# A change to a kernel

A Trainium2 kernel in raw Bass. Each change is traced through the code before it is run; then its result is given, and at the end why.

## The inputs

From the reference program:

~~~python
D_MODEL = 1024
BATCH = 1
SEQ = 256
DEPTH = 2
HEAD_DIM = 64
N_DIFF_HEADS = 4
DIFF_V_DIM = 2 * HEAD_DIM
DIFF_QK = N_DIFF_HEADS * 2 * HEAD_DIM
DIFF_WIDTH = N_DIFF_HEADS * DIFF_V_DIM
N_FOX_HEADS = 8
FOX_WIDTH = N_FOX_HEADS * HEAD_DIM
N_BUCKETS = 32
MAX_DISTANCE = 128
Q_BLOCK = 128
N_KEYS = 128
N_EXPERTS = N_KEYS * N_KEYS
PEER_HEADS = 8
PEER_TOPK = 16
PEER_QDIM = 256
PEER_HALF = PEER_QDIM // 2
TOKEN_BLOCK = 128
EPS = 1e-6
IN_SIZES = (DIFF_QK, DIFF_QK, DIFF_WIDTH, FOX_WIDTH, FOX_WIDTH, FOX_WIDTH, N_FOX_HEADS, D_MODEL, D_MODEL)
IN_WIDTH = sum(IN_SIZES)
N_META = 16
BLOCK = 128
MLA_HEADS = 4
Q_LORA = 256
KV_LORA = 256
QK_NOPE = 128
QK_ROPE = 64
QK_HEAD = QK_NOPE + QK_ROPE
V_HEAD = 128
MLA_WIDTH = MLA_HEADS * V_HEAD
RET_HEADS = 4
RET_HEAD = 128
RET_WIDTH = RET_HEADS * RET_HEAD
MIX_WIDTH = MLA_WIDTH + RET_WIDTH
IN_SIZES_2 = (Q_LORA, KV_LORA, QK_ROPE, RET_WIDTH, RET_WIDTH, RET_WIDTH, RET_WIDTH)
N_IN = sum(IN_SIZES_2)
ROPE_BASE = 10000.0
def setup_inputs(seed=0):
    out = dict(first_inputs(seed))
    for name, value in second_inputs(seed + 1).items():
        if name != "x":
            out[name + "_2"] = value
    return out
def setup_inputs(seed=0):
    import zlib
    import numpy as np
    out = dict(_drawn_inputs(seed))
    spreads = {}
    factors = {'norm2_g': 4.837,
     'q_a_norm_g_2': 6.656,
     'kv_a_norm_g_2': 2.85,
     'q_norm_g_2': 6.089,
     'k_norm_g_2': 6.881,
     'mla_out_norm_g_2': 3.222,
     'ret_norm_g_2': 5.749,
     'ret_norm_b_2': 5.63,
     'ffn_norm_g_2': 3.385}
    for name, (base, spread) in spreads.items():
        noise = np.random.default_rng([zlib.crc32(name.encode()), seed]).standard_normal(out[name].shape)
        drawn = base * np.exp(spread * noise) if base else spread * noise
        out[name] = __import__('jax').numpy.asarray(drawn.astype(out[name].dtype))
    for name, factor in factors.items():
        out[name] = (out[name] * factor).astype(out[name].dtype)
    return out
~~~

## The kernel

This version passes the check below. Parts that the changes do not touch are left out, as marked.

~~~python
import math
from contextlib import ExitStack
import numpy as np
import concourse.bass as bass
from concourse import mybir
ALU = mybir.AluOpType
ACT = mybir.ActivationFunctionType
AX = mybir.AxisListType
F32 = mybir.dt.float32
U32 = mybir.dt.uint32
P = 128
D = 1024
# ... lines 13 to 20 left out
DH = 4
FH = 8
MAPS = 2 * DH + FH
BUCKETS = 32
MAX_DIST = 128
PH = 8
TOPK = 16
NEXP = 128 * 128
SLOTS = PH * TOPK
RANKS = [(0, 1, 16), (1, 1, 8), (2, 1, 5), (3, 1, 4), (4, 1, 3), (5, 3, 2), (8, 8, 1)]
CAND = sum(n * m for _, n, m in RANKS)
MH = 4
RH = 4
QKH = 192
DFF = 2816
FC = DFF // P
# ... lines 37 to 42 stand in the diff
PAIRS = PH // 2
PART = 2 * TOPK
GROUPS = PART // GB
BANKS = 4
C1_N1, C1_N2, C1_SUB, C1_LAM, C1_BF, C1_LI, C1_FF, C1_KEY = 0, 8, 16, 17, 273, 274, 276, 340
# ... lines 48 to 54 stand in the diff
GROUPS_A = (["st1", "dq", "bc1", "dk", "dv", "fq", "fk", "ff", "fv"] + [f"gate{t}" for t in range(4)]
            + ["fo0", "dst", "fo1", "dbc", "do0", "do1", "out0", "out1", "wq0", "st2", "s0", "hn0", "hn1"]
            + ["wq1", "wq2", "s1", "wq3", "s2", "s3"])
NG = len(GROUPS_A)
GA = {n: i for i, n in enumerate(GROUPS_A)}
FREED = {"bc1": ("a_h", KC + 1), "dbc": ("a_y", 1), "fo0": ("a_fo", 1), "fo1": ("a_fo", 2),
         "do0": ("a_do", 1), "do1": ("a_do", 2), "out0": ("a_x", 1), "out1": ("a_x", 2)}
EVACS = [n for n in GROUPS_A if n not in FREED]
FREED.update({n: ("a_evac", i + 1) for i, n in enumerate(EVACS)})
PER_TILE = {"a_pj": NG, "a_evac": len(EVACS), "a_sq": 5, "a_s": MAPS, "a_t": DH + FH, "a_o": DH + FH, "a_e": MAPS,
            "a_pt": DH + FH, "a_or": DH + FH, "a_misc": 2, "a_h": KC + 1, "a_xr": 4, "a_sr": MAPS, "a_p": MAPS, "a_y": 3,
# ... lines 66 to 72 stand in the diff
DENSE = (0, 1, 5, 6, 7, 21, 22, 25, 30)
def summed(q):
    return SUMMED[q // GROUPS_TILE] + (q // GROUPS_TILE < UNITS - 1 and (q - 1) % GROUPS_TILE in DENSE)
PE_ROWS = [GB - summed(q) for q in range(UNITS * GROUPS_TILE)]
DIAG_SLOTS = max(PE_ROWS)
def pe_rows(n):
    return sum(PE_ROWS[:n])
def summed_rows(n):
    return GB * n - pe_rows(n)
def rows_used(n):
    return pe_rows(n) + (n - 1) // GROUPS_TILE
SLOT = ([0, 1, 2, 3, 4, 5, 6, 7] + [8 + i // 2 for i in range(MAPS + 2)]
        + [17, 18, 19, 20, 21, 22, 23, 24] + [25, 26, 28, 30])
STEPS_A = len(SLOT)
UNIT = {2 * h + 1: h for h in range(DH)} | {2 * DH + h: DH + h for h in range(FH)}
T0 = META + P
LATE = 4
# ... lines 90 to 114 left out
def per_unit(name, t, l):
    first, meta = int(l == 0), int(t == 0)
    return {"b_evac": len(EVACS2[t, l]), "b_sq": len(squares2(l)), "b_r": len(roots2(l)), "b_sk": 1, "b_gq": 1, "b_f": KC * first, "b_m": first, "b_bc": 1, "b_kp": 1, "b_xr": KC, "b_raw": 2,
# ... lines 118 to 136 left out
TILE_ORDER2 = [0, 5, 1, 2, 3, 4] + list(range(6, TILES2))
TILE_LAST2 = {t: (["cqB", "v" if t else "vm", "rqB", "rkB", "rv" if t else "rvm", "rgB", "outB", "outD"]
                  + [f"u{j}" for j in range(FC // 2)] + [f"dn{c}" for c in range(KC)]) for t in range(2)}
TILE_COLS2 = [TILE] * 5 + [3584] + [TILE] * 13 + [FC * P] * 8
# ... lines 141 to 166 left out
def program(nc, x_in, meta_in, ws, c1_in, c2_in, fin_g, rel, k1_in, k2_in, eu, ev, out):
    with ExitStack() as ctx:
        def sem(name):
            return ctx.enter_context(nc.semaphore(name))
# ... lines 171 to 173 left out
            def sb(name, shape, dt=F32):
                return stack.enter_context(nc.sbuf_tensor(name, shape, dt))
# ... lines 176 to 184 left out
        used = {}
        def region(stack, name):
            base = tensors(stack)
            used[name] = 0
            def sb(n, shape, dt=F32):
                used[name] += math.prod(shape[1:])
                return base(n, shape, dt)
            return sb
        sb = tensors(ctx)
        wring = sb("wring", [P, 2, TILE])
        xT = sb("xT", [P, KC, T2])
        fing = sb("fing", [P, KC])
        kst = sb("kst", [P, K_OH])
        ones = sb("ones", [P, 1])
# ... lines 199 to 210 stand in the diff
            lam = sb("lam", [P, 8])
            hA = sb("hA", [P, KC, P])
            sqA = hA
            gate = sb("gate", [P, 16, P])
            qT = gate
            qm = sb("qm", [P, KC, P])
            dqT, fqT, mgT = qm[:, 0:4, :], qm[:, 4:8, :], qm
            dkT, fkT = sb("dkT", [P, 4, SEQ]), sb("fkT", [P, 4, SEQ])
            dv, fv = sb("dv", [P, 2, 512]), sb("fv", [P, 2, 512])
            ydT, yfT = sb("ydT", [P, 4, P]), sb("yfT", [P, 4, P])
            logit_exp = sb("logit_exp", [P, 4, SEQ])
            nl, ex = logit_exp[:, 0:2, :], logit_exp[:, 2:4, :]
            foT = logit_exp[:, :, :].rearrange("p a n -> p (a n)").rearrange("p (c t) -> p c t", c=KC)
            raw = foT
            prob = sb("prob", [P, 4, SEQ])
            pr, pt = prob[:, 0:2, :], prob[:, 2:4, :]
# ... lines 227 to 233 stand in the diff
        k2st = sb("k2st", [P, NK2])
        kn0 = [sb(f"kn0_{l}", [P, MH, T0]) for l in range(DEPTH)]
        kr0 = [sb(f"kr0_{l}", [64, MH, T0]) for l in range(DEPTH)]
        rk0 = [sb(f"rk0_{l}", [P, RH, T0]) for l in range(DEPTH)]
        v0, rv0 = ([sb(f"{n}0_{l}", [P, 512]) for l in range(DEPTH)] for n in ("v", "rv"))
        vm, rvm = ([sb(f"{n}m_{l}", [META, 512]) for l in range(DEPTH)] for n in ("v", "rv"))
        hB = sb("hB", [P, KC, T0])
        stb = sb("stb", [P, 176])
        gq = sb("gq", [P, 2])
        rgb = sb("rgb", [P, 8])
        with ExitStack() as ffn:
            sf = tensors(ffn)
# ... lines 246 to 250 left out
        rq = sb("rq", [P, RH, T0])
        qn, qr = sb("qn", [P, MH, T0]), sb("qr", [64, MH, T0])
        yT = sb("yT", [P, KC, T0])
        sqc, sqq, sqk, sqm = rq, yT[:, 0:4, :], yT[:, 4:8, :], qn
        soft = sb("soft", [P, 6 * T0 + 4 * P + 2 * T0 + 2 * P])
        bcs = sb("bcs", [P, T0])
        soft0, turned0 = soft[:, 0:6 * T0], soft[:, 6 * T0:]
        sqx = xr = part(soft, 0, KC, T0)
        gs = part(soft, KC * T0, 2, T0)
        nl0, ex0, pr0 = (part(soft0, 2 * T0 * i, 2, T0) for i in range(3))
        rot = soft0[:, 0:4 * T0].rearrange("p (h t) -> p h t", h=4)
        pt0, rp0 = part(turned0, 0, 2, 2 * P), part(turned0, 4 * P, 2, T0 + P)
        sqr = part(turned0, 0, 4, T0)
# ... lines 264 to 270 stand in the diff
        with ExitStack() as gather_stage:
            sb = tensors(gather_stage)
            urow = sb("urow", [P, UB, D])
            vrow = sb("vrow", [P, UB, D])
            diag = sb("diag", [P, 2 * DIAG_SLOTS, P])
            acc = sb("acc", [P, D])
            h2n = sb("h2n", [P, 2, D])
            sil0, rot0 = part(h2n[:, 0, :], 0, RH, T0), part(h2n[:, 0, :], RH * T0, 2, T0)
            sq2_0 = part(h2n[:, 0, :], 0, KC, P)
            keys = sb("keys", [P, PAIRS, 512])
            eqw = sb("eqw", [P, TOPK * CAND])
            eq = part(eqw, 0, TOPK, CAND)
            work, junk = part(eqw, 0, 4, P), part(eqw, 512, 128)
# ... lines 284 to 291 left out
            gvec = urow[0:DH, 1, 0:384]
            toeplitz = urow[:, 2, :].rearrange("p (h n) -> p h n", h=DH)
        with ExitStack() as late:
            sb = tensors(late)
            wlate = sb("wlate", [P, LATE, TILE])
# ... lines 297 to 303 left out
        ring = [wring[:, 0, :], wring[:, 1, :], w3[:]]
        PA = [bank("pa0"), bank("pa1")]
        EA = [bank("ea0"), bank("ea1")]
        S = [bank("s0"), bank("s1")]
        PT = bank("ptb")
        O = bank("ob")
        A = {n: sem(n) for n in PER_TILE}
        B = {n: sem(n) for n in PER_UNIT}
        b_step, b_cols = sem("b_step"), sem("b_cols")
        a_step, a_lam, a_lexp, a_cols = sem("a_step"), sem("a_lam"), sem("a_lexp"), sem("a_cols")
        u_free, v_free = sem("u_free"), sem("v_free")
        gelu_done, gate_exp, e_acc = sem("gelu_done"), sem("gate_exp"), sem("e_acc")
        diag_done, e_step, e_gmax, e_idx, e_key, e_x = (sem(n) for n in (
            "diag_done", "e_step", "e_gmax", "e_idx", "e_key", "e_x"))
# ... lines 318 to 323 stand in the diff
        scratch_out, scratch_in, out_full = sem("scratch_out"), sem("scratch_in"), sem("out_full")
        def window_order(lead, attend, experts, layer2):
            for s in attend(0):
                yield
            e = experts()
            for k in range(lead * TURN):
                next(e)
                yield
            for w in range(1, UNITS):
                a, step = attend(w), 0
                for slot in range(PAIRS * GROUPS):
                    for k in range(TURN):
                        next(e)
                        yield
                    while step < len(SLOT) and SLOT[step] <= slot:
# ... lines 339 to 350 left out
        def tokens_of(tt):
            return slice(META + tt * P, META + (tt + 1) * P)
        class Tile:
            def __init__(self, u):
                self.u, self.l, self.tt = u, u // 2, u % 2
            def at(self, name, k):
                return self.u * PER_TILE[name] + k
            def wait(self, eng, name, k):
                eng.wait_ge(A[name], self.at(name, k))
            def inc(self, ins, name):
                ins.then_inc(A[name], 1)
            def filled(self, eng, group):
                self.wait(eng, "a_pj", GA[group] + 1)
# ... lines 364 to 366 left out
            def bank(self, group):
                return PA[(self.u * NG + GA[group]) % 2]
        class Unit:
            def __init__(self, v):
# ... lines 371 to 374 left out
                self.main = slice(0, P) if self.t else slice(META, T0)
                self.x = slice(T0, T2) if self.t else slice(0, T0)
# ... lines 377 to 389 left out
            def filled(self, eng, group):
                eng.wait_ge(A["a_pj"], UNITS * NG + self.q(group) + 1)
# ... lines 392 to 394 left out
            def bank(self, group):
                return (PA + EA)[self.q(group) % RING2]
            def squared(self, eng, name):
                self.wait(eng, "b_sq", squares2(self.l).index(name) + 1)
            def rooted(self, eng, name):
                self.wait(eng, "b_r", roots2(self.l).index(name) + 1)
            def s_use(self, name):
                return S_USES[self.t].index(name)
            def check(self, names):
                for n in names:
                    if self.made.get(n, 0) != per_unit(n, self.t, self.l):
                        print("COUNT", self.v, n, self.made.get(n, 0), "declared", per_unit(n, self.t, self.l))
# ... lines 407 to 418 stand in the diff
        scratch = nc.dram_tensor("bias_scratch", [DH, 384], F32, kind="Internal")
        block = ctx.enter_context(nc.Block())
        @block.sync
# ... lines 422 to 440 stand in the diff
                    sp.wait_ge(e_x, 2 * UNITS)
                else:
                    sp.wait_ge(A["a_pj"], layer2_taken(n - LATE - 2))
                w, full, _ = layer2_slot(n)
                i = TILE_ORDER2[n % TILES2]
                c = TILE_COLS2[i]
                sp.dma_start(w[:, 0:c], ws[DEPTH * TILES1 + n // TILES2 % DEPTH * TILES2 + i, :, 0:c]).then_inc(full, 16)
            for t in range(2):
                for k in range(0, KC, KC // 2):
                    sp.wait_ge(B["b_x"], Unit(2 * t + 1).at("b_x", 4 + k + KC // 2))
                    sp.dma_start(out[:, k:k + KC // 2, t * P:(t + 1) * P], xT[:, k:k + KC // 2, tokens_of(t)]).then_inc(out_full, 16)
            sp.wait_ge(out_full, 64)
        @block.tensor
        def _(pe):
            def attend(u):
                T = Tile(u)
                l, tt = T.l, T.tt
                n = (tt + 1) * P
# ... lines 459 to 465 stand in the diff
                    q = u * NG + GA[name] - 2
                    if q >= 0:
                        name_, k = FREED[GROUPS_A[q % NG]]
                        pe.wait_ge(A[name_], q // NG * PER_TILE[name_] + k)
                    return T.bank(name)
                def column_sums(name, squares, after, summed):
                    b = group(name)
                    for c, (s, o) in enumerate(squares):
                        if c in after:
                            T.wait(pe, "a_sq", after[c])
                        m = pe.matmul(b[:, o * P:(o + 1) * P], s, ones[:, 0:1].to_broadcast([P, P]), start=not summed or c == 0,
                                      stop=not summed or c == len(squares) - 1)
                    T.inc(m, "a_pj")
                def spread(name, at, k, r):
# ... lines 480 to 484 left out
                    T.inc(m, "a_pj")
                def features(name, w, c0, act, kcs, arriving=None):
                    b = group(name)
                    for c in range(4):
                        for k in range(kcs):
                            if c == 0 and arriving and k in arriving[1]:
                                T.wait(pe, arriving[0], arriving[1][k])
                            m = pe.matmul(b[:, c * P:(c + 1) * P], w[:, k, (c0 + c) * P:(c0 + c + 1) * P], act[:, k, :],
                                          start=k == 0, stop=k == kcs - 1)
                    T.inc(m, "a_pj")
                def tokens(name, w):
# ... lines 496 to 498 left out
                    T.inc(m, "a_pj")
                def scores(i):
                    fo = i >= 2 * DH
# ... lines 502 to 506 left out
                    if i == 2 * DH:
# ... lines 508 to 511 left out
                    j = i - 2 * DH if fo else i
                    q, k = (fqT, fkT) if fo else (dqT, dkT)
                    r = slice(64 * (j % 2), 64 * (j % 2) + 64)
                    o = S[i % 2][:, 0:n]
                    m = pe.matmul(o, q[r, j // 2, :], k[r, j // 2, 0:n], start=True, stop=not fo)
                    if fo:
                        pe.matmul(o, foxc[:, tt * P:(tt + 1) * P], ident[0:FH, j:j + 1].to_broadcast([FH, n]),
# ... lines 519 to 521 left out
                def turn(v, i):
# ... lines 523 to 525 left out
                    for c in range(tt + 1):
                        m = pe.transpose(PT[:, c * P:(c + 1) * P], pr[:, v % 2, c * P:(c + 1) * P], ident)
                    T.inc(m, "a_t")
                def values(v):
# ... lines 530 to 534 left out
                    x, c = (dv, v) if v < DH else (fv, (v - DH) // 2)
                    for t in range(tt + 1):
                        m = pe.matmul(O[:, 0:P], x[:, t, c * P:(c + 1) * P], pt[:, v % 2, t * P:(t + 1) * P],
                                      start=t == 0, stop=t == tt)
# ... lines 539 to 541 left out
                if u == 0:
                    pe.wait_ge(const_full, 48)
                    pe.matmul(PT[0:DH, 0:384], relb[:], onehot, start=True, stop=True).then_inc(setup_pe, 1)
# ... lines 545 to 559 left out
                T.inc(m, "a_pj")
                yield
                tokens("fv", weights(5, KC))
                if u == 0:
                    pe.wait_ge(scratch_in, 16)
                    for h in range(DH):
# ... lines 566 to 569 left out
                for i in range(MAPS + 2):
                    if i < MAPS:
# ... lines 572 to 578 left out
                        if i % 4 == 3:
                            T.inc(m, "a_pj")
                    if i - 1 in UNIT:
                        turn(UNIT[i - 1], i - 1)
# ... lines 583 to 586 left out
                T.wait(pe, "a_or", DH + FH)
                features("fo0", w, 0, yfT, 4)
                column_sums("dst", [(sqA[:, h, :], h) for h in range(DH)], {0: 3}, False)
                yield
                features("fo1", w, 4, yfT, 4)
                spread("dbc", 10, DH, 2)
# ... lines 593 to 603 left out
                def key_scores(t):
# ... lines 605 to 609 left out
                    T.inc(m, "a_pj")
# ... lines 611 to 616 left out
                for hf in range(2):
# ... lines 618 to 620 left out
                    T.inc(m, "a_pj")
# ... lines 622 to 631 left out
            def experts():
                for q in range(UNITS * GROUPS_TILE):
                    u, g = divmod(q, GROUPS_TILE)
# ... lines 635 to 657 left out
                pe.wait_ge(e_acc, summed_rows(UNITS * GROUPS_TILE))
# ... lines 659 to 663 left out
            def layer2(v):
# ... lines 665 to 668 left out
                def weights(i, kcs, width=TILE):
                    w, full, n = layer2_slot(v * TILES2 + i)
                    pe.wait_ge(full, n)
                    return w[:, 0:width].rearrange("p (k n) -> p k n", k=kcs)
                def group(name):
# ... lines 674 to 677 left out
                    elif q == -RING2:
                        Tile(UNITS - 1).evacuated(pe, GROUPS_A[NG - 1])
                    elif q == 2 - RING2:
                        pe.wait_ge(e_x, 2 * (UNITS - 1))
                    return U.bank(name)
                def done(m):
                    m.then_inc(A["a_pj"], 1)
                def rows(x, k, r=slice(0, P)):
# ... lines 686 to 706 left out
                def features(name, w, cs, act, kcs, m=P, arriving=None):
                    b = group(name)
                    for i, c in enumerate(cs):
                        for k in range(kcs):
                            if i == 0 and arriving and k in arriving[1]:
                                U.wait(pe, arriving[0], arriving[1][k])
                            x = pe.matmul(b[0:m, i * T:(i + 1) * T], w[:, k, c:c + m], act[:, k, 0:T], start=k == 0,
                                          stop=k == kcs - 1)
                    done(x)
                def tokens(name, w, c, act, kcs, r, m):
                    b = group(name)
                    for k in range(kcs):
                        x = pe.matmul(b[0:m, :], act[:, k, r], w[:, k, c:c + 512], start=k == 0, stop=k == kcs - 1)
# ... lines 720 to 761 left out
                def turn(h):
# ... lines 763 to 767 left out
                def values(h):
                    U.wait(pe, "b_pt", TURNS2[t].index(f"m{h}") + 1)
                    o = o_part(f"m{h}")
                    e = slice(h * P, (h + 1) * P)
# ... lines 772 to 789 left out
                def ret_sums(h):
# ... lines 791 to 794 left out
                    e = slice(h * P, (h + 1) * P)
# ... lines 796 to 802 left out
                def head_sums(name, parts, n):
                    b = group(name)
                    at = 0
                    for s in range(U.c):
                        for h in range(4):
                            for i, (x, sq_) in enumerate(parts):
                                if s == 0 and h == 0 and sq_:
                                    U.squared(pe, sq_)
                                m = pe.matmul(b[:, at * n:(at + 1) * n], rows(x, h, slice(0, x.shape[0]))[s],
# ... lines 812 to 815 left out
                def query_sums(b):
# ... lines 817 to 819 left out
                    for s in range(U.c):
                        for h in range(4):
                            pe.matmul(b[:, at * n:(at + 1) * n], rows(sqq, h)[s], ones[:].to_broadcast([P, n]), start=True, stop=False)
                            yield
                            pe.matmul(b[:, at * n:(at + 1) * n], rows(sqr, h, slice(0, 64))[s], ones[0:64, :].to_broadcast([64, n]), start=False, stop=True)
                            yield
                            at += 1
                def key_sums(b):
# ... lines 828 to 830 left out
                    for s in range(U.c):
                        pe.matmul(b[:, at * n:(at + 1) * n], sqp[:, main if s == 0 else slice(0, P)], ones[0:64, :].to_broadcast([64, n]), start=True, stop=True)
# ... lines 833 to 882 left out
                if not t:
                    tokens("vm", wkv, 512, cq[:, 2:4, :], 2, slice(0, META), META)
# ... lines 885 to 926 left out
                turn(0)
                scores(2)
                if not t:
                    tokens("rvm", w, 0, hB, KC, slice(0, META), META)
# ... lines 931 to 933 left out
                turn(1)
# ... lines 935 to 938 left out
                turn(2)
# ... lines 940 to 944 left out
                turn(3)
# ... lines 946 to 1003 left out
                for c in range(KC):
                    w = weights(8 + FC // 2 + c, FC, FC * P)
                    first = ("b_act", {k: k // 2 + 1 for k in range(FC)}) if c == 0 else None
                    features(f"dn{c}", w, (0,), actT, FC, P, first)
# ... lines 1008 to 1015 left out
        def _(act):
            def attend(u):
                T = Tile(u)
                l, tt = T.l, T.tt
                n = (tt + 1) * P
                tx, own = tokens_of(tt), slice(tt * P, (tt + 1) * P)
# ... lines 1022 to 1029 left out
                def deviation(name):
                    T.filled(act, name)
                    b = T.bank(name)
                    act.activation(st[:, 1:2], b[:, 0:1], ACT.Identity, scale=1.0 / D, bias=eps[:, 0:1])
                    T.inc(act.activation(st[:, 0:1], b[:, 0:1], ACT.Sqrt, scale=1.0 / D, bias=eps[:, 0:1]), "a_evac")
                def exps(i):
# ... lines 1036 to 1038 left out
                    T.inc(act.activation(ex[:, i % 2, 0:n], nl[:, i % 2, 0:n], ACT.Exp, scale=-1.0,
                                         bias=nmax[:, i % 2, 0:1], accum_out=esum[:, i % 2, 0:1]), "a_e")
# ... lines 1041 to 1045 left out
                def outputs(v):
                    T.wait(act, "a_o", v + 1)
                    if v < DH:
                        i = act.activation(ydT[:, v, :], O[:, 0:P], ACT.Copy)
                    else:
                        r = slice(64 * (v % 2), 64 * (v % 2) + 64)
                        i = act.activation(yfT[r, (v - DH) // 2, :], O[r, 0:P], ACT.Copy)
# ... lines 1053 to 1060 left out
                if u == 0:
                    act.wait_ge(setup_pe, 1)
                    act.activation(gvec, PT[0:DH, 0:384], ACT.Copy).then_inc(setup_act, 1)
# ... lines 1064 to 1069 left out
                out("dv", dv[:, tt, :])
# ... lines 1071 to 1075 left out
                T.inc(act.activation(fox[:, 0, :], T.bank("ff")[0:FH, 0:P], ACT.Identity, bias=cols[0:FH, C1_BF:C1_BF + 1]),
                      "a_evac")
                if tt == 0:
# ... lines 1079 to 1083 left out
                T.inc(act.activation(fox[:, 4, :], fox[:, 3, :], ACT.Ln, bias=eps[0:FH, 1:2]), "a_misc")
                yield
                out("fv", fv[:, tt, :])
# ... lines 1087 to 1100 left out
                T.wait(act, "a_or", DH)
                T.inc(act.activation(sqA[:, 0:DH, :], ydT[:], ACT.Square), "a_sq")
                T.filled(act, "dst")
                T.inc(act.activation(st[:, 6:6 + DH], first_columns(T.bank("dst"), 0, DH, P), ACT.Sqrt, scale=1.0 / P, bias=eps[:, 0:1]),
# ... lines 1105 to 1143 left out
                if u == UNITS - 1:
# ... lines 1145 to 1163 left out
            def layer2(v):
# ... lines 1165 to 1176 left out
                def deviation(name, k, first=False):
                    U.filled(act, name)
                    b = U.bank(name)
                    if first:
                        U.inc(act.activation(stb[:, 16:17], b[:, k * P:k * P + 1], ACT.Identity, scale=EPS / D, bias=eps[:, 3:4]), "b_m")
                        U.wait(act, "b_m", 1)
                        act.activation(stb[:, 155:156], b[:, 0:1], ACT.Identity, scale=1.0 / D, bias=stb[:, 16:17])
                        act.activation(stb[:, 152:153], b[:, 0:1], ACT.Sqrt, scale=1.0 / D, bias=stb[:, 16:17])
                    r = slice(1, k + 1) if first else slice(0, k)
                    act.activation(stb[:, 155 + r.start:155 + r.stop], first_columns(b, r.start, r.stop, P), ACT.Identity, scale=1.0 / D, bias=eps[:, 0:1])
                    U.inc(act.activation(stb[:, 152 + r.start:152 + r.stop], first_columns(b, r.start, r.stop, P), ACT.Sqrt, scale=1.0 / D, bias=eps[:, 0:1]),
                          "b_evac")
                def exps(h):
# ... lines 1190 to 1192 left out
                    U.inc(act.activation(ex[:, h % 2, 0:n], nl[:, h % 2, 0:n], ACT.Exp, scale=stb[:, 40 + h:41 + h],
                                         bias=stb[:, 122 + h % 2:123 + h % 2], accum_out=stb[:, 126 + h % 2:127 + h % 2]), "b_e")
# ... lines 1195 to 1251 left out
                for s in range(c):
                    act.activation(stb[:, 18 + s:19 + s], b[:, (c + s) * P:(c + s) * P + 1], ACT.Sqrt, scale=1.0 / 256, bias=stb[:, 172 + s:173 + s])
                    m = act.activation(stb[:, 16 + s:17 + s], b[:, s * P:s * P + 1], ACT.Identity, scale=EPS / 256, bias=stb[:, 174 + s:175 + s])
# ... lines 1255 to 1276 left out
                for s in range(c):
                    act.activation(stb[:, 24 + 4 * s:28 + 4 * s], first_columns(b, 4 * s, 4 * s + 4, wide(9 * c)), ACT.Sqrt, scale=1.0 / QKH,
                                   bias=stb[:, 16 + s:17 + s])
                copy("sqk", stb[:, 48:48 + 5 * c], first_columns(b, 4 * c, 9 * c, wide(9 * c)))
                U.rooted(act, "q")
                U.inc(act.activation(stb[:, 66:66 + 4 * c], stb[:, 58:58 + 4 * c], ACT.Sqrt, scale=1.0 / QKH, bias=eps[:, 0:1]),
# ... lines 1283 to 1319 left out
                U.inc(act.activation(stb[:, 90:90 + 4 * c], first_columns(U.bank("sm"), 0, 4 * c, wide(4 * c)), ACT.Sqrt, scale=1.0 / P, bias=eps[:, 0:1]),
# ... lines 1321 to 1325 left out
                for s in range(c):
                    m = act.activation(stb[:, 106 + 4 * s:110 + 4 * s], first_columns(U.bank("sr"), 4 * s, 4 * s + 4, wide(4 * c)), ACT.Sqrt, scale=1.0 / P,
                                       bias=stb[:, 172 + s:173 + s])
# ... lines 1329 to 1356 left out
            act.dma_start(onehot, k1_in[0:BUCKETS, K_OH:NK1]).then_inc(const_full, 16)
            act.dma_start(relb[:], rel).then_inc(const_full, 16)
            act.dma_start(kst[:], k1_in[:, 0:K_OH]).then_inc(const_full, 16)
# ... lines 1360 to 1364 left out
        def _(dve):
# ... lines 1366 to 1368 left out
            def step(ins):
                ins.then_inc(a_step, 1)
                settled["a"] += 1
            def settle():
                dve.wait_ge(a_step, settled["a"])
            def estep(ins):
                ins.then_inc(e_step, 1)
                settled["e"] += 1
            def esettle():
                dve.wait_ge(e_step, settled["e"])
            def attend(u):
                T = Tile(u)
# ... lines 1381 to 1387 stand in the diff
                    step(dve.reciprocal(st[:, 2:3], st[:, 0:1]))
                    settle()
                    step(stt(st[:, 3:4], st[:, 1:2], -0.5, st[:, 2:3], ALU.mult, ALU.mult))
                    settle()
                    step(tt_(st[:, 4:5], st[:, 3:4], st[:, 2:3], ALU.mult))
                    settle()
                    T.inc(stt(st[:, 5:6], st[:, 4:5], 1.5, st[:, 2:3], ALU.add, ALU.mult), "a_r")
                def norm(group, gain):
                    T.filled(dve, group)
                    for c in range(KC):
                        T.inc(stt(hA[:, c, :], xT[:, c, tx], cols[:, gain + c:gain + c + 1], T.bank(group)[:, 0:P],
                                  ALU.mult, ALU.mult), "a_h")
# ... lines 1400 to 1402 left out
                def logits(i):
# ... lines 1404 to 1406 left out
                    b = bias[:, i // 2, keyed] if i < 2 * DH else mask[:, keyed]
                    T.inc(dve.tensor_tensor_reduce(out=nl[:, i % 2, 0:n], in0=S[i % 2][:, 0:n], in1=b, scale=-1.0,
                                                   scalar=BIG, op0=ALU.add, op1=ALU.min,
                                                   accum_out=nmax[:, i % 2, 0:1]), "a_sr")
                def probs(i):
# ... lines 1412 to 1415 left out
                    if i < 2 * DH and i % 2:
                        step(dve.tensor_scalar(erec[:, p, 0:1], erec[:, p, 0:1], lam[:, 5:6], None, ALU.mult))
                        settle()
                        m = stt(pr[:, v % 2, 0:n], ex[:, p, 0:n], erec[:, p, 0:1], pr[:, v % 2, 0:n], ALU.mult, ALU.add)
# ... lines 1420 to 1424 left out
                if tt == 0:
                    dve.wait_ge(a_cols, 16 * (l + 1))
                    for a in range(2):
                        o = C1_LAM + 128 * a
                        m = dve.tensor_tensor_reduce(out=junk[:, 64 * a:64 * a + 64], in0=cols[:, o:o + 64],
                                                     in1=cols[:, o + 64:o + 128], scale=1.0, scalar=0.0, op0=ALU.mult,
                                                     op1=ALU.add, accum_out=lam[:, a:a + 1])
# ... lines 1432 to 1453 left out
                T.inc(stt(fox[:, 2, :], fox[:, 1, :], -2.0, fox[:, 0, :], ALU.mult, ALU.add), "a_z")
                if tt == 0:
                    dve.wait_ge(a_lexp, l + 1)
                    step(tt_(lam[:, 4:5], lam[:, 3:4], lam[:, 2:3], ALU.subtract))
                    settle()
                    tt_(lam[:, 5:6], lam[:, 4:5], cols[:, C1_LI:C1_LI + 1], ALU.subtract)
                    step(tt_(lam[:, 6:7], cols[:, C1_SUB:C1_SUB + 1], cols[:, C1_LI + 1:C1_LI + 2], ALU.mult))
                T.wait(dve, "a_misc", 2)
                step(tt_(fox[:, 4, :], fox[:, 1, :], fox[:, 4, :], ALU.subtract))
                settle()
                T.inc(dve.tensor_tensor_scan(foxc[:, own], eps[0:FH, 1:2].to_broadcast([FH, P]), fox[:, 4, :],
                                             foxc[:, P - 1:P] if tt else 0.0, ALU.mult, ALU.add), "a_c")
                yield
                if u == 0:
                    dve.wait_ge(const_full, 48)
                    dve.tensor_scalar(nsel[:], kst[0:FH, K_ID:K_ID + FH], -1.0, None, ALU.mult)
# ... lines 1470 to 1478 stand in the diff
                for i in range(MAPS + 2):
                    if i < MAPS:
                        logits(i)
                    if 1 <= i <= MAPS:
                        probs(i - 1)
                    yield
                T.evacuated(dve, "dst")
                T.inc(dve.reciprocal(st[:, 10:10 + DH], st[:, 6:6 + DH]), "a_r")
                T.filled(dve, "fo0")
                T.inc(stt(flat(foT[:, 0:4, :]), flat(gate[:, 8:12, :]), 1.0, T.bank("fo0")[:], ALU.add, ALU.mult), "a_fo")
                yield
                T.filled(dve, "fo1")
                T.inc(stt(flat(foT[:, 4:8, :]), flat(gate[:, 12:16, :]), 1.0, T.bank("fo1")[:], ALU.add, ALU.mult), "a_fo")
# ... lines 1492 to 1495 left out
                for hf in range(2):
                    c = slice(4 * hf, 4 * hf + 4)
                    T.filled(dve, f"do{hf}")
                    T.inc(stt(flat(mgT[:, c, :]), flat(gate[:, c, :]), 1.0, T.bank(f"do{hf}")[:], ALU.add, ALU.mult), "a_do")
                    T.wait(dve, "a_do", hf + 1)
                    T.inc(tt_(mgT[:, c, :], mgT[:, c, :], foT[:, c, :], ALU.add), "a_y")
                yield
                for hf in range(2):
                    x = xT[:, 4 * hf:4 * hf + 4, tx]
                    T.filled(dve, f"out{hf}")
                    T.inc(stt(x, T.bank(f"out{hf}")[:].rearrange("p (c t) -> p c t", c=4), 0.5, x, ALU.mult, ALU.add), "a_x")
# ... lines 1507 to 1538 left out
            def best_keys(k, h0=0, h1=2):
                u, t = divmod(k, PAIRS)
# ... lines 1541 to 1550 left out
            def best_pairs(k, h0=0, h1=2):
                t4 = lambda x: x[:, :, :].rearrange("p (h a) k -> p h a k", a=2)[:, h0:h1]
                n = h1 - h0
                dve.tensor_scalar(t4(topf)[:, :, 0, :], t4(topi)[:, :, 0, :], 128.0, float(NEXP * (k // (2 * PAIRS))),
                                  ALU.mult, ALU.add)
                estep(dve.tensor_copy(t4(topf)[:, :, 1, :], t4(topi)[:, :, 1, :]))
                esettle()
                for dst, src in ((cnd, topv), (cidx, topf)):
                    off = 0
                    for i0, ni, nj in RANKS:
                        m = tt_(dst[:, h0:h1, off:off + ni * nj].rearrange("p h (a b) -> p h a b", a=ni),
                                t4(src)[:, :, 0, i0:i0 + ni].unsqueeze(3).to_broadcast([P, n, ni, nj]),
                                t4(src)[:, :, 1, 0:nj].unsqueeze(2).to_broadcast([P, n, ni, nj]), ALU.add)
# ... lines 1564 to 1568 left out
            def best_experts(k, h0=0, h1=2):
# ... lines 1570 to 1574 left out
                for h in range(h0, h1):
# ... lines 1576 to 1580 left out
                    estep(dve.tensor_reduce(idxf[:, TOPK * h:TOPK * h + TOPK], eq, AX.X, ALU.add))
                    esettle()
                chosen = slice(TOPK * h0, TOPK * h1)
                dve.tensor_scalar(idx[:, k % 2, chosen], idxf[:, chosen], 0.0, None, ALU.add).then_inc(e_idx, 1)
            def pair_gates(k):
                dve.wait_ge(gate_exp, k + 1)
                estep(dve.tensor_reduce(gsum[:, 0, :], gexp[:], AX.X, ALU.add))
# ... lines 1588 to 1593 left out
            def expert_sum(u):
                dve.wait_ge(v_free, pe_rows((u + 1) * GROUPS_TILE) + u + 1)
                for hf in range(2):
                    x = xT[:, 4 * hf:4 * hf + 4, tokens_of(u % 2)]
                    total = (S if u == UNITS - 1 else EA)[hf]
                    tt_(x, x, total[:].rearrange("p (c t) -> p c t", c=4), ALU.add).then_inc(e_x, 1)
            def sum_rows(q, first, last):
                for i in range(PE_ROWS[q], GB)[first:last]:
# ... lines 1602 to 1610 left out
                    else:
                        m = stt(acc[:], vrow[:, b, :], w, acc[:], ALU.mult, ALU.add)
                    m.then_inc(e_acc, 1)
            def experts():
                for q in range(TURNS_E * GROUPS):
                    k, g = divmod(q, GROUPS)
# ... lines 1617 to 1619 left out
                    for i in range(GB):
                        b = GB * (g % 2) + i
                        dve.wait_ge(u_full[b], 16 * (q // 2 + 1))
                        dve.tensor_tensor_reduce(out=urow[:, b, :], in0=urow[:, b, :], in1=h2n[:, u % 2, :],
                                                 scale=1.0, scalar=0.0, op0=ALU.mult, op1=ALU.add,
# ... lines 1625 to 1657 left out
                expert_sum(UNITS - 1)
                yield
            def layer2(v):
# ... lines 1661 to 1674 left out
                def root(group, k):
# ... lines 1676 to 1686 left out
                    U.inc(stt(stb[:, 167:167 + k], b, 1.5, r, ALU.add, ALU.mult), "b_r")
# ... lines 1688 to 1692 left out
                def rotate(name, dst, p, k):
# ... lines 1694 to 1701 left out
                    U.inc(tt_(d, d, tmp, ALU.add), "b_rr")
                def turn64(dst, src, k):
# ... lines 1704 to 1709 left out
                    return tt_(dst, dst, tmp, ALU.add)
                def centered(name, dst, m, k):
                    U.filled(dve, name)
                    b = U.bank(name)[0:m, :].rearrange("p (h e) -> p h e", h=RH)
                    bstep(dve.tensor_reduce(stb[0:m, 130:134], b, AX.X, ALU.add))
# ... lines 1715 to 1718 left out
                    U.inc(stt(dst.rearrange("p (h e) -> p h e", h=RH), b, square,
                              stb[0:m, 134:138].unsqueeze(2).to_broadcast([m, RH, P]), ALU.mult, ALU.add), "b_rv")
# ... lines 1721 to 1724 left out
                def logits(h):
# ... lines 1726 to 1728 left out
                    U.inc(dve.tensor_tensor_reduce(out=nl[:, h % 2, 0:n], in0=b[:, 0:n], in1=mask2[:, T2 - n:T2], scale=-1.0,
                                                   scalar=BIG, op0=ALU.add, op1=ALU.min,
# ... lines 1731 to 1755 left out
                def meta_logits():
# ... lines 1757 to 1760 left out
                    U.inc(tt_(x, b, mask2[0:META, T0:T0 + META].unsqueeze(1).to_broadcast([META, MH, META]), ALU.add), "b_sr")
# ... lines 1762 to 1767 left out
                def meta_probs():
# ... lines 1769 to 1772 left out
                    bstep(dve.tensor_reduce(mcol[:, 1, :], x, AX.X, ALU.add))
# ... lines 1774 to 1782 left out
                def gated(p):
                    U.wait(dve, "b_rt", p + 1)
                    s = sil[:, 2 * p:2 * p + 2, 0:T]
                    bstep(stt(s, s, 1.0, (rot1 if t else rot0)[:, :, 0:T], ALU.add, ALU.mult))
                if l == 0:
# ... lines 1788 to 1791 left out
                    else:
                        dve.wait_ge(meta_full, 32)
                        Tile(UNITS - 1).evacuated(dve, "s3")
                        Tile(UNITS - 1).filled(dve, "s3")
# ... lines 1796 to 1841 left out
                for s in range(c):
                    at = 48 + 4 * c + s
                    m = stt(stb[:, 58 + 4 * s:62 + 4 * s], stb[:, 48 + 4 * s:52 + 4 * s], stb[:, 22 + s:23 + s],
                            stb[:, at:at + 1].to_broadcast([P, 4]), ALU.mult, ALU.add)
# ... lines 1846 to 1905 left out
                for h in range(RH):
# ... lines 1907 to 1911 left out
                    U.inc(stt(x, x, rgb[:, 4 + h:5 + h], sil[:, h, 0:T], ALU.add, ALU.mult), "b_y")
                yield
                for i in range(4):
# ... lines 1915 to 1917 left out
                    U.inc(tt_(x, x, two(U.bank(name)), ALU.add), "b_x")
# ... lines 1919 to 1931 left out
                for j in range(FC // 2):
                    g = gt[:, j % 2, :, 0:T]
                    U.wait(dve, "b_gt", j + 1)
                    if j == 0:
                        U.wait(dve, "b_raw", 1)
                        U.inc(stt(g, g, 1.0, gs[:, :, 0:T], ALU.add, ALU.mult), "b_g")
# ... lines 1938 to 1942 left out
                    else:
                        U.filled(dve, f"g{j}")
                        U.inc(stt(g, g, 1.0, two(U.bank(f"g{j}")), ALU.add, ALU.mult), "b_g")
# ... lines 1946 to 1950 left out
                for i in range(KC):
                    U.filled(dve, f"dn{i}")
                    x = xT[:, i, U.x]
                    U.inc(stt(x, U.bank(f"dn{i}")[:, 0:T], 0.5, x, ALU.mult, ALU.add), "b_x")
# ... lines 1955 to 1973 left out
        def _(pool):
# ... lines 1975 to 1978 left out
            pool.dma_start(toeplitz, bass.AP(tensor=scratch, offset=0, ap=[[1, P], [384, DH], [1, 256]]))\
# ... lines 1980 to 1984 left out
            def rows_u(q):
                k, g = divmod(q, GROUPS)
# ... lines 1987 to 1994 left out
            def rows_v(q):
                k, g = divmod(q, GROUPS)
# ... lines 1997 to 2009 left out
def padded(t):
    out = np.zeros(t.shape[:-1] + (TILE,), t.dtype)
# ... lines 2012 to 2060 left out
        for at, name in ((C2_N1, "attn_norm_g_2"), (C2_N2, "ffn_norm_g_2"), (C2_QA, "q_a_norm_g_2"),
                         (C2_KVA, "kv_a_norm_g_2"), (C2_MO, "mla_out_norm_g_2"), (C2_RG, "ret_norm_g_2"),
                         (C2_RB, "ret_norm_b_2")):
            c = column(a[name][l])
            o[:, at:at + c.shape[1]] = c
        for at, name in ((C2_QG, "q_norm_g_2"), (C2_KG, "k_norm_g_2")):
            o[:, at] = a[name][l][:P]
            o[:64, at + 1] = a[name][l][P:]
        o[:, C2_KPE:] = a["w_in_2"][l][:, 512:576].reshape(KC, P, 64).transpose(1, 0, 2).reshape(P, KC * 64)
    return out
def constants1():
    k = np.zeros((P, NK1), np.float32)
    p = np.arange(P)
# ... lines 2074 to 2081 stand in the diff
    exact = BUCKETS // 2
    nf = np.maximum(dist, 1).astype(np.float32)
    large = exact + (np.log(nf / exact) / np.float32(math.log(MAX_DIST / exact)) * (BUCKETS - exact)).astype(np.int32)
    bucket = np.where(dist < exact, dist, np.minimum(large, BUCKETS - 1))
    k[:BUCKETS, K_OH:K_OH + 384] = bucket[None, :] == np.arange(BUCKETS)[:, None]
    return k
def constants2():
    k = np.zeros((P, NK2), np.float32)
    p = np.arange(P)
    for h in range(RH):
        lg = math.log(1.0 - 2.0 ** (-5.0 - h))
        diff = np.arange(T2)[None, :] - p[:, None]
        k[:, K2_D + T2 * h:K2_D + T2 * (h + 1)] = np.where(diff >= 0, np.exp(np.maximum(diff, 0) * lg), 0.0) * P ** -0.5
# ... lines 2095 to 2102 left out
def kernel(**inputs):
    import concourse.bacc as bacc
    from concourse.bass_utils import run_bass_kernel_spmd
    a = {k: np.asarray(v) for k, v in inputs.items()}
    feed = {
        "x": a["x"][0].T.reshape(KC, P, SEQ).transpose(1, 0, 2),
        "meta": a["meta_tokens_2"].T.reshape(KC, P, META).transpose(1, 0, 2),
        "weights": layout_stream(a),
        "cols1": layout_cols1(a),
        "cols2": layout_cols2(a),
        "final_g": column(a["final_norm_g"]),
        "rel_bias": a["rel_bias"],
        "const1": constants1(),
        "const2": constants2(),
# ... lines 2117 to 2123 stand in the diff
        arrays[f"in_{name}"] = v
        args.append(nc.dram_tensor(f"in_{name}", v.shape, mybir.dt.from_np(v.dtype), kind="ExternalInput").ap())
    args.append(nc.dram_tensor("out_x", (P, KC, SEQ), F32, kind="ExternalOutput").ap())
    program(nc, *args)
    r = run_bass_kernel_spmd(nc, [arrays], core_ids=[0])
    got = np.asarray(r.results[0]["out_x"])
    return np.ascontiguousarray(got.transpose(2, 1, 0).reshape(1, SEQ, D))
~~~

## The check

Each version is built for the chip and then run in the instruction-level simulator with its race detector on. The run must end, and the outputs must be finite and agree with the reference within bounds. A version can fail by a data race, a semaphore race, a deadlock, NaN or inf, wrong values, a read of memory that it has not written, or a refusal by the build. The simulator fills memory that was never written with NaN and refuses most reads of bytes that still belong to an earlier tile.

## Change 1, to the kernel above

~~~diff
--- before.py
+++ after.py
@@ -37,6 +37,7 @@
 TILE = 4096
 RING = 3
 TILES1 = 18
+KEPT = 0
 TILES2 = 27
 GB = 4
 UB = 2 * GB
@@ -48,7 +49,7 @@
 NC1 = 596
 C2_N1, C2_N2, C2_QA, C2_KVA, C2_QG, C2_KG, C2_MO, C2_RG, C2_RB, C2_KPE = 0, 8, 16, 18, 20, 22, 24, 28, 32, 36
 NC2 = C2_KPE + KC * 64
-K_ID, K_FLIP, K_MASK, K_IOTA, K_OH = 0, 128, 256, 640, 690
+K_ID, K_FLIP, K_MASK, K_IOTA, K_OH = 0, 128, 256, 512, 562
 NK1 = K_OH + 384
 K2_D, K2_CR, K2_SR, K2_CM, K2_SM, K2_MASK = 0, 1088, 1360, 1632, 1904, 2176
 NK2 = K2_MASK + T2
@@ -66,7 +67,12 @@
             "a_fo": 2, "a_do": 2, "a_x": 2, "a_c": 1, "a_z": 1, "a_r": 3}
 LAST_GROUP = (["dq", "dk", "dv", "fq", "fk", "fv"] + [f"gate{t}" for t in range(4)] + ["fo1", "do1", "out0", "out1"]
               + [f"wq{t}" for t in range(4)])
+STREAMED = TILES1 - 1
 UNITS = 2 * DEPTH
+def streamed_at(u, t):
+    return u * STREAMED + t - (t > KEPT)
+def ring_uses(slot):
+    return len(range(slot, UNITS * STREAMED, RING))
 TURNS_E = UNITS * PAIRS
 GROUPS_TILE = PAIRS * GROUPS
 SUMMED = (1, 1, 1, 4)
@@ -199,12 +205,12 @@
         eps = sb("eps", [P, 4])
         ident = kst[:, K_ID:K_ID + P]
         flip = kst[:, K_FLIP:K_FLIP + P]
-        mask = kst[:, K_MASK:K_MASK + 384]
+        mask = kst[:, K_MASK:K_MASK + 2 * P]
         iota = kst[:, K_IOTA:K_IOTA + CAND]
         zeros = eps[:, 2:3].to_broadcast([P, 512])
         with ExitStack() as first:
             sb = region(first, "first")
-            w3 = sb("w3", [P, TILE])
+            w3, kept = sb("w3", [P, TILE]), sb("kept", [P, TILE])
             cols = sb("cols", [P, NC1])
             relb = sb("relb", [BUCKETS, DH])
             nmax, esum, erec = (sb(n, [P, 2, 1]) for n in ("nmax", "esum", "erec"))
@@ -227,7 +233,7 @@
             fox = prob[0:FH, :, :].rearrange("p a n -> p (a n)")[:, 0:5 * P].rearrange("p (a n) -> p a n", a=5)
             foxc = sb("foxc", [FH, SEQ])
             st = sb("st", [P, 16])
-            bias = sb("bias", [P, DH, 384])
+            bias = sb("bias", [P, DH, 2 * P])
             nsel = sb("nsel", [FH, FH])
         sb = region(ctx, "second")
         cols2 = sb("cols2", [P, NC2])
@@ -264,7 +270,7 @@
         msoft = sb("msoft", [META, 3, MH * META])
         mcol = sb("mcol", [META, 4, MH])
         if used["first"] > used["second"]:
-            sb("spare", [P, used["first"] - used["second"]])
+            sb("spare", [P, used["first"] - used["second"] + 64])
         cosR, sinR = (k2st[:, c:c + T2] for c in (K2_CR, K2_SR))
         cosM, sinM = (k2st[0:64, c:c + T2] for c in (K2_CM, K2_SM))
         mask2 = k2st[:, K2_MASK:K2_MASK + T2]
@@ -318,6 +324,7 @@
         w_full = [sem(f"w_full{i}") for i in range(RING + LATE)]
         u_full = [sem(f"u_full{i}") for i in range(UB)]
         v_full = [sem(f"v_full{i}") for i in range(UB)]
+        kept_full = sem("kept_full")
         x_full, const_full, meta_full, const2_full = (sem(n) for n in ("x_full", "const_full", "meta_full", "const2_full"))
         memset_done, setup_dve = sem("memset_done"), sem("setup_dve")
         setup_pe, setup_act = sem("setup_pe"), sem("setup_act")
@@ -407,12 +414,12 @@
                         assert False, n
         def layer2_slot(n):
             if n < DEPTH * TILES2:
-                return ring[n % 2], w_full[n % 2], 16 * (UNITS * TILES1 // RING + n // 2 + 1)
+                return ring[n % 2], w_full[n % 2], 16 * (ring_uses(n % 2) + n // 2 + 1)
             n -= DEPTH * TILES2
             k, turn = n % (LATE + 2), n // (LATE + 2) + 1
             if k < LATE:
                 return wlate[:, k, :], w_full[RING + k], 16 * turn
-            return ring[k - LATE], w_full[k - LATE], 16 * (UNITS * TILES1 // RING + TILES2 + turn)
+            return ring[k - LATE], w_full[k - LATE], 16 * (ring_uses(k - LATE) + TILES2 + turn)
         def layer2_taken(n):
             v, i = divmod(n, TILES2)
             return UNITS * NG + Unit(v).q(TILE_LAST2[v // DEPTH][i]) + 1
@@ -422,19 +429,28 @@
         def _(sp):
             sp.dma_start(xT[:, :, META:T2], x_in).then_inc(x_full, 16)
             sp.dma_start(cols[:, 0:NC1], c1_in[0, :, :]).then_inc(a_cols, 16)
-            for n in range(UNITS * TILES1):
+            for m in range(UNITS * TILES1):
+                v, i = divmod(m, TILES1)
+                tile = ws[v // 2 * TILES1 + i, :, :]
+                n = streamed_at(v, i)
+                if i == KEPT:
+                    if v % 2 == 0:
+                        if v:
+                            sp.wait_ge(A["a_pj"], (v - 1) * NG + GA[LAST_GROUP[KEPT]] + 1)
+                        sp.dma_start(kept[:], tile).then_inc(kept_full, 16)
+                    continue
                 if n >= RING:
-                    u, t = divmod(n - RING, TILES1)
-                    sp.wait_ge(A["a_pj"], u * NG + GA[LAST_GROUP[t]] + 1)
-                sp.dma_start(ring[n % RING], ws[n // (2 * TILES1) * TILES1 + n % TILES1, :, :])\
-                  .then_inc(w_full[n % RING], 16)
-                if n == 8:
+                    u, t = divmod(n - RING, STREAMED)
+                    sp.wait_ge(A["a_pj"], u * NG + GA[LAST_GROUP[t + (t >= KEPT)]] + 1)
+                sp.dma_start(ring[n % RING], tile).then_inc(w_full[n % RING], 16)
+                if m == 8:
                     sp.dma_start(xT[:, :, 0:META], meta_in).then_inc(meta_full, 16)
                     sp.dma_start(fing[:], fin_g).then_inc(meta_full, 16)
             for n in range(2 * DEPTH * TILES2):
                 m = n - DEPTH * TILES2
                 if n < 2:
-                    sp.wait_ge(A["a_pj"], (UNITS - 1) * NG + GA[LAST_GROUP[TILES1 - RING + n]] + 1)
+                    last = max(k for k in range(UNITS * STREAMED) if k % RING == n) % STREAMED
+                    sp.wait_ge(A["a_pj"], (UNITS - 1) * NG + GA[LAST_GROUP[last + (last >= KEPT)]] + 1)
                 elif m < 0:
                     sp.wait_ge(A["a_pj"], layer2_taken(n - 2))
                 elif m < LATE:
@@ -459,7 +475,10 @@
                 kcol = cols[:, C1_KEY:C1_KEY + 256].rearrange("p (a n) -> p a n", a=2)
                 wff = cols[:, C1_FF:C1_FF + KC * FH].rearrange("p (k n) -> p k n", k=KC)
                 def weights(t, kcs):
-                    i = u * TILES1 + t
+                    if t == KEPT:
+                        pe.wait_ge(kept_full, 16 * (l + 1))
+                        return kept[:].rearrange("p (k n) -> p k n", k=kcs)
+                    i = streamed_at(u, t)
                     pe.wait_ge(w_full[i % RING], 16 * (i // RING + 1))
                     return ring[i % RING].rearrange("p (k n) -> p k n", k=kcs)
                 def group(name):
@@ -1381,7 +1400,7 @@
                 l, tt = T.l, T.tt
                 n = (tt + 1) * P
                 tx, own = tokens_of(tt), slice(tt * P, (tt + 1) * P)
-                keyed = slice(0, P) if tt == 0 else slice(P, 3 * P)
+                keyed = slice(P, 2 * P) if tt == 0 else slice(0, 2 * P)
                 flat = lambda v: v.rearrange("p c t -> p (c t)")
                 def root(group):
                     T.evacuated(dve, group)
@@ -1470,9 +1489,7 @@
                     dve.wait_ge(setup_pe, 2)
                     for h in range(DH):
                         f = S[h // 2][:, 256 * (h % 2):256 * (h % 2) + 256]
-                        tt_(bias[:, h, 0:P], f[:, P:2 * P], mask[:, 0:P], ALU.add)
-                        tt_(bias[:, h, P:2 * P], f[:, 0:P], mask[:, P:2 * P], ALU.add)
-                        m = tt_(bias[:, h, 2 * P:3 * P], f[:, P:2 * P], mask[:, 2 * P:3 * P], ALU.add)
+                        m = tt_(bias[:, h, :], f, mask, ALU.add)
                     m.then_inc(setup_dve, 1)
                     dve.wait_ge(setup_dve, 1)
                 yield
@@ -2074,8 +2091,7 @@
     k[:, K_ID:K_ID + P] = np.eye(P)
     k[:, K_FLIP:K_FLIP + P] = np.eye(P)[::-1]
     causal = np.where(p[:, None] >= p[None, :], 0.0, NEG)
-    k[:, K_MASK:K_MASK + P] = causal
-    k[:, K_MASK + 2 * P:K_MASK + 3 * P] = causal
+    k[:, K_MASK + P:K_MASK + 2 * P] = causal
     k[:, K_IOTA:K_IOTA + CAND] = np.arange(CAND)
     y = np.arange(384)
     dist = np.maximum(255 - y, 0)
@@ -2117,7 +2133,7 @@
         "expert_u": a["expert_u"],
         "expert_v": a["expert_v"],
     }
-    nc = bacc.Bacc("TRN2", target_bir_lowering=False, num_devices=1)
+    nc = bacc.Bacc("TRN2", target_bir_lowering=False, num_devices=1, dynamic_dma_scratch_size=4096)
     arrays, args = {}, []
     for name, v in feed.items():
         v = np.ascontiguousarray(v)
~~~

### Trace

**Step 1. The hunks, in order.**
- `KEPT = 0`: weight tile 0 of a layer leaves the ring.
- `K_IOTA`, `K_OH` drop by 128: `kst`, `NK1` and `const1` shrink.
- `STREAMED = 17`, `streamed_at`, `ring_uses`: ring index and `w_full` totals.
- `mask` is 256 wide; new SBUF tensor `kept` [128, 4096] in region "first".
- `bias` is [128, 4, 256].
- `spare` gains 64 columns.
- New semaphore `kept_full`.
- `layer2_slot`: `w_full` base becomes `ring_uses`.
- Sync loop: `kept` loads, ring waits on `a_pj`, `m == 8`, the first two layer-2 waits.
- PE `weights`: reads `kept` or the ring.
- `keyed` slices.
- Bias setup: one `tt_` per head, from `S`.
- `constants1`: mask layout.
- `dynamic_dma_scratch_size=4096`.

**Step 2. Ring indices.** `streamed_at(u, t) = 17u + t - 1` for t ≥ 1, so n runs 0..67.
- m=1: n=0, slot 0, tile 1. PE at u=0, t=1: i=0, waits `w_full[0]` ≥ 16.
- m=4: n=3, waits for `divmod(0,17)` = (0,0), `LAST_GROUP[1]` = "dk", the last reader of tile 1 in slot 0.
- m=19 (v=1, i=1): n=17, slot 2, waits on (0,14), `LAST_GROUP[15]` = "wq1". The slot held n=14, tile 15. PE waits `w_full[2]` ≥ 16·6 = 96, after loads 2,5,8,11,14,17.
- m=71: n=67, slot 1, waits on (3,13), `LAST_GROUP[14]` = "wq0". PE waits 16·23 = 368.

Each refill is issued after its predecessor was consumed, so a slot never has two DMAs in flight. The source `ws[v // 2 * 18 + i]` equals the old index. Writer and reader agree.

**Step 3. `kept`.** It is loaded at m=0 and m=36. Is the reload early? At v=2 the wait is `(v - 1) * NG + GA["dq"] + 1`; NG = 36 and GA["dq"] = 1, so `a_pj` ≥ 38. That is the increment on unit 1's last "dq" matmul, and `LAST_GROUP[0]` = "dq" is tile 0's last reader. The Trainium skill, "TensorE: Matmul & The Clock Gate", states that matmuls complete in program order, so unit 0's reads are also done. PE waits for 16 in units 0 and 1 and for 32 in units 2 and 3. The value 32 needs both loads, and the second is issued only after the wait at 38. No cycle arises: group 38 needs nothing that sync issues after m=36.

**Step 4. Handover to layer 2.** `ring_uses` gives 23, 23, 22 (0..66, 1..67, 2..65), against 24 each before. For n=0: `last` = 66 % 17 = 15, `LAST_GROUP[16]` = "wq2". For n=1: 67 % 17 = 16, `LAST_GROUP[17]` = "wq3". Both name the tiles really last in slots 0 and 1. PE's first wait is 16·(23+0+1) = 384 on each. In the late part each slot has had 27 more loads, so 16·(23+27+turn) follows. Could the later wait ("wq3", earlier "wq2") block PE? "wq3" is group 33 of unit 3 and needs only tile n=67 in slot 1, and unit 3's attention must finish without layer-2 tile 1. The merged PE order is left out; the old code already held tile 1 back until group 31 of the same unit, two groups earlier. `m == 8` still fires, since i=8 is not `KEPT`.

**Step 5. Mask and bias.** The new mask is [zeros | causal]. The old `bias` was [f1+causal | f0+0 | f1+causal]. The new one is f + mask = [f0 | f1+causal]. For tt=0, `slice(P, 2P)` gives f1+causal, 128 wide; for tt=1, `slice(0, 2P)` gives [f0 | f1+causal], 256 wide. `mask[:, keyed]` gives causal and [0 | causal]. All four equal the old values. The `tt_` has one PSUM input, which DVE allows, and shapes are [128, 256]. `K_IOTA` = 512 and `K_OH` = 512+50 = 562. One check remains in `k[:BUCKETS, K_OH:K_OH + 384]`, which follows the name. The last `tt_` still carries `setup_dve`.

**Step 6. Overlay geometry.** `first` closes, then "second", `gather_stage` and `late` are allocated. `spare` pads "second" so that the gather tensors, live together with "first", start above it. `used["first"]` in fp32 columns:
w3 4096, kept 4096, cols 596, relb 4, stats 6, lam 8, hA 1024, gate 2048, qm 1024, dkT/fkT 2048, dv/fv 2048, ydT/yfT 1024, logit_exp 1024, prob 1024, foxc 256, st 16, bias 1024, nsel 8 = 21374. The old total is 21374 − 4096 + 512 = 17790.

"second", with T0 = 144, T2 = 272: cols2 548, k2st 2448, kn0/kr0/rk0 3456, v0/rv0 2048, vm/rvm 2048, hB 1152, stb/gq/rgb 186, rq/qn/qr 1728, yT 1152, soft 1920, bcs 144, msoft/mcol 208 = 17038. Lines 246 to 250 are left out. On the printed lines `spare` exists and is 21374 − 17038 + 64 = 4400 columns. `kept` adds no alignment padding and the 64 columns widen the margin, so the gather tensors still start above "first".

**Step 7. What now overlaps what.** `kept` lies at columns 4100..8192 of the region, under kn0 to v0. Its last read is unit 3's "dq". Everything after it up to `bias` moves up 4096. The late-read `gate`/`qT` (read up to "s3") moves from about 5740..7790 to 9840..11880, under vm, rvm, hB and `stb`. `hA` moves under v0/vm. `cols`, read for keys at the end, moves from kn0/kr0 to rv0. Are layer-2 writes ordered after those reads? The printed DVE waits are `Tile(UNITS - 1).evacuated(dve, "s3")` and `.filled(dve, "s3")`, and PE has `Tile(UNITS - 1).evacuated(pe, GROUPS_A[NG - 1])`. The writes to vm, hB and `stb` follow these. The other waits are left out; nothing printed shows an unordered write.

**Step 8. Space.** Persistent: wring 8192, xT 2176, fing 8, kst 562, ones/eps 5 = 10943 columns, 43,772 bytes. Region: 21438 columns, 85,752 bytes. Gather: urow 8192, vrow 8192, diag 2·3·128 = 768, acc 1024, h2n 2048, keys 2048, eqw 800 = 23072 columns, 92,288 bytes. Sum: 221,812 bytes. The Trainium skill, "SBUF — State Buffer", gives 224 KiB per partition (229,376 bytes) less the descriptor scratch. With 4096 reserved, about 225,100 remain, a slack of about 3,300 bytes or 830 columns. Lines 284 to 291 hold unprinted tensors (topv, topi, topf, cnd, cidx, idx, idxf, gexp and gsum among them). From their uses: three of 64 columns, two of 100, idx 64, idxf 32, gexp 32, about 520 plus gates, roughly 2 to 3 KiB. That fits narrowly but cannot be closed. `late` has wlate 16384 columns against 23072, with its remainder left out. Cross-check on the old version: it was (3648 − 128)·4 = 14,080 bytes smaller, 207,732 against about 212,800. The change spends 14,080 and frees 12,288.

**Step 9. The smaller scratch.** The pool queue issues the toeplitz DMA (128 × 4 runs of 1 KiB) and the row gathers. The Trainium skill, "Debugging Trainium Hangs", names descriptor overflow of this carve-out as a cause of hangs. It does not say what 4 KiB holds. The gather lines are left out. The toeplitz copy has 512 runs over 16 engines, 32 pairs of 16 bytes each, which is small.

**Step 10. Forecast.** No fault follows from the printed lines. Ring, `kept` and layer-2 counts agree, and the bias values are unchanged. The riskiest new access is the reload of `kept`, closed by `sp.wait_ge(A["a_pj"], (v - 1) * NG + GA[LAST_GROUP[KEPT]] + 1)`. Open risks by order of meeting: a space refusal at build (slack about 3,300 bytes before unprinted tensors), the reduced scratch, then a race from the shifted overlay. Each is possible only; a pass is expected.

Verdict before the run: it passes the check (chance of passing: 66 in 100).

### Result

The version passed the check. It also gave the right result on a Trainium2 chip.

## Why change 1 passed

A near version read memory that it had not written, or went out of bounds:

~~~text
RuntimeError: Attempt to read data for sbuf tensor bias (id: 33) accessed memory that's potentially conflicting with
  - urow (line 181, 
~~~

From that version to this one:

~~~diff
--- before.py
+++ after.py
@@ -271,5 +271,5 @@
         mcol = sb("mcol", [META, 4, MH])
         if used["first"] > used["second"]:
-            sb("spare", [P, used["first"] - used["second"]])
+            sb("spare", [P, used["first"] - used["second"] + 64])
         cosR, sinR = (k2st[:, c:c + T2] for c in (K2_CR, K2_SR))
         cosM, sinM = (k2st[0:64, c:c + T2] for c in (K2_CM, K2_SM))
~~~

The weakest place is the SBUF overlay. The gather tensors are live together with region "first" and are allocated after "second", so `urow` must start above `bias` and `nsel`, the last tensors of "first". This rule comes from the code: `spare` raises "second" to the size of "first". But `used[name] += math.prod(shape[1:])` counts bare columns, 21374 for "first", and not allocated addresses.

The near version lacks only `+ 64`. Its message names the pair: a read of `bias` hit bytes that also belong to `urow`. The shortfall therefore passed the 8 columns of `nsel`. The likely source is allocator padding of `cols` (596), `relb` (4) and `nmax`, `esum`, `erec` (2 each); nothing printed shows how tensors are padded. With an assumed 8-column rounding (not run), "first" gains 26 columns and the printed "second" gains 10 (`cols2`, `gq`), a gap of 16. The line `sb("spare", [P, used["first"] - used["second"] + 64])` covers that.

The unpadded line also stood in the earlier passing kernel. There "first" counted 17790 against a printed 17038, and the printed lines do not show why it passed; one possibility is that the left-out lines 246 to 250 made "second" the larger region. On a chip, writes to `urow` would likely corrupt the tail of `bias` in the near version (not run).

The trace in hindsight. Partly a wrong cause: step 6 reached the deciding line but said the 64 columns "widen the margin"; without them `urow` overlaps `bias`. Step 3: "NG = 36" and "≥ 38" are false; NG is 32, the wait is 34. Step 4: "group 33" and "group 31" are 29 and 27. Step 7: `kept` starts at 4096, not "4100"; `hA` (8806 to 9830) lies under vm/rvm, not "v0/vm"; `gate` starts above vm, which ends at 9524. Also in step 7, `kept` (4096 to 8192) reaches past v0 into rv0, which starts at 7476, and `cols` (8192 to 8788) lies under vm as well as rv0, which ends at 8500. Step 6's 4400, step 8's 14,080 cross-check, step 7's waits and step 9 rested on left-out lines. The pass settles the space doubt and the simulated overlay race; the chip run shows the 4096 scratch sufficed there.

To carry over. When a change enlarges a freed SBUF region whose top is protected by a filler sized from summed shapes, check the filler against allocated addresses, padding of small tensors included. Confirm that the next live tensor starts above the region's last tensor.
